# A change to a kernel

A Trainium2 kernel in Tile. Each change is traced through the code before it is run; then its result is given, and at the end why.

## The inputs

From the reference program:

~~~python
D_MODEL = 1024
BATCH = 1
SEQ = 1024
DEPTH = 1
CHUNK = 64
WIDTH_A = D_MODEL // 2
HEAD_DIM_A = 128
N_HEADS_A = WIDTH_A // HEAD_DIM_A
CONV_K = 4
WIDTH_B = D_MODEL - WIDTH_A
HEAD_DIM_B = 64
N_HEADS_B = WIDTH_B // HEAD_DIM_B
IDX_HEADS = 8
IDX_DIM = 64
TOPK_KEYS_MAX = 256
Q_BLOCK = 128
REL_BUCKETS = 32
REL_MAX_DIST = 1024
N_EXPERTS = 32
TOP_K = 4
D_FF_EXPERT = 1024
SWIGLU_ALPHA = 1.702
SWIGLU_LIMIT = 7.0
MOE_BLOCK = 128
EPS = 1e-6
IN_SPLITS = (3 * WIDTH_A, WIDTH_A, N_HEADS_A, N_HEADS_A, 3 * WIDTH_B, IDX_HEADS * IDX_DIM, IDX_DIM, IDX_HEADS)
D_IN = 3 * WIDTH_A + WIDTH_A + 2 * N_HEADS_A + 3 * WIDTH_B + IDX_HEADS * IDX_DIM + IDX_DIM + IDX_HEADS
kernel_name = "hybrid_gdn_dsa_moe_block"
_drawn_inputs = setup_inputs
def setup_inputs(seed: int = 0) -> dict:
    key = jax.random.key(seed)
    ks = jax.random.split(key, 24)
    f32 = jnp.float32
    nrm = lambda k, shape, s: jax.random.normal(k, shape, f32) * s
    D = D_MODEL
    return {
        'x': nrm(ks[0], (BATCH, SEQ, D), 1.0),
        'c': nrm(ks[1], (BATCH, D), 1.0),
        'rel_bias': nrm(ks[2], (REL_BUCKETS, N_HEADS_B), 0.5),
        'mod_w': nrm(ks[3], (DEPTH, D, 6 * D), 0.5 * D ** -0.5),
        'mod_b': nrm(ks[4], (DEPTH, 6 * D), 0.02),
        'norm_mix_w': 1.0 + nrm(ks[5], (DEPTH, D), 0.02),
        'norm_ffn_w': 1.0 + nrm(ks[6], (DEPTH, D), 0.02),
        'w_in': nrm(ks[7], (DEPTH, D, D_IN), D ** -0.5),
        'conv_w': nrm(ks[8], (DEPTH, CONV_K, 3 * WIDTH_A), 0.5),
        'a_log': jnp.log(jax.random.uniform(ks[9], (DEPTH, N_HEADS_A), f32, 1.0, 16.0)),
        'dt_bias': nrm(ks[10], (DEPTH, N_HEADS_A), 0.1),
        'gdn_norm_w': 1.0 + nrm(ks[11], (DEPTH, HEAD_DIM_A), 0.02),
        'q_norm_w': 1.0 + nrm(ks[12], (DEPTH, HEAD_DIM_B), 0.02),
        'k_norm_w': 1.0 + nrm(ks[13], (DEPTH, HEAD_DIM_B), 0.02),
        'w_out': nrm(ks[14], (DEPTH, D, D), D ** -0.5),
        'router_w': nrm(ks[15], (DEPTH, D, N_EXPERTS), D ** -0.5),
        'router_b': nrm(ks[16], (DEPTH, N_EXPERTS), 0.01),
        'w1': nrm(ks[17], (DEPTH, N_EXPERTS, D, 2 * D_FF_EXPERT), D ** -0.5),
        'b1': nrm(ks[18], (DEPTH, N_EXPERTS, 2 * D_FF_EXPERT), 0.02),
        'w2': nrm(ks[19], (DEPTH, N_EXPERTS, D_FF_EXPERT, D), D_FF_EXPERT ** -0.5),
        'b2': nrm(ks[20], (DEPTH, N_EXPERTS, D), 0.02),
    }
def setup_inputs(seed=0):
    import zlib
    import numpy as np
    out = dict(_drawn_inputs(seed))
    spreads = {}
    factors = {'rel_bias': 3.423,
     'norm_mix_w': 5.654,
     'norm_ffn_w': 12.367,
     'a_log': 3.345,
     'dt_bias': 8.0,
     'gdn_norm_w': 8.0,
     'q_norm_w': 8.0,
     'k_norm_w': 8.0,
     'router_b': 27.218,
     'b1': 27.709,
     'b2': 64.0}
    for name, (base, spread) in spreads.items():
        noise = np.random.default_rng([zlib.crc32(name.encode()), seed]).standard_normal(out[name].shape)
        drawn = base * np.exp(spread * noise) if base else spread * noise
        out[name] = __import__('jax').numpy.asarray(drawn.astype(out[name].dtype))
    for name, factor in factors.items():
        out[name] = (out[name] * factor).astype(out[name].dtype)
    return out
~~~

## The kernel

This version passes the check below. Parts that the changes do not touch are left out, as marked.

~~~python
import math
from contextlib import ExitStack
import ml_dtypes
import numpy as np
import concourse.bass as bass
import concourse.tile as tile
from concourse import mybir
from concourse.masks import make_identity
F32 = mybir.dt.float32
F32R = mybir.dt.float32r
BF = mybir.dt.bfloat16
I32 = mybir.dt.int32
AF = mybir.ActivationFunctionType
ALU = mybir.AluOpType
AX = mybir.AxisListType
PSUM = bass.MemoryType.PSUM
DRAM = bass.MemoryType.DRAM
P = 128
T = 1024
D = 1024
NT = T // P
KD = D // P
NH_A = 4
NH_B = 8
NE = 32
# ... lines 26 to 29 left out
ALPHA = 1.702
ITER = 12
STOP = None
LAG2 = 2
# ... lines 34 to 43 stand in the diff
def prepare(x, c, rel_bias, mod_w, mod_b, norm_mix_w, norm_ffn_w, w_in, conv_w, a_log, dt_bias,
            gdn_norm_w, q_norm_w, k_norm_w, w_out, router_w, router_b, w1, b1, w2, b2):
    f = lambda t: np.ascontiguousarray(np.asarray(t))
    A = {}
    A['x'] = f(x).reshape(T, D)
# ... lines 49 to 93 left out
        same = (r >> (k + 1)) == (c >> (k + 1))
# ... lines 95 to 97 left out
def bcast_rows(ap, n, off=0, parts=P):
    return bass.AP(tensor=ap.tensor, offset=ap.offset + off, ap=[[0, parts], [1, n]])
def mix(*streams):
    st = [[iter(g), n, 0] for g, n in streams]
# ... lines 102 to 111 left out
    for _ in stream:
        pass
class K:
    def __init__(self, nc, tc, A, out, dbg):
        self.nc, self.tc, self.A, self.out, self.dbg = nc, tc, A, out, dbg
        self.es = ExitStack()
# ... lines 118 to 120 left out
    def build(self):
        nc, tc, A = self.nc, self.tc, self.A
        with ExitStack() as es:
            self.cp = cp = es.enter_context(tc.tile_pool(name="const", bufs=1))
            self.dr = es.enter_context(tc.tile_pool(name="dram", bufs=1, space=DRAM))
            self.ident = cp.tile([P, P], F32, name="ident")
# ... lines 127 to 134 left out
            self.dQK = dt("dQK", [8, P, T])
            self.dV = dt("dV", [T, 512])
            self.dM = dt("dM", [4, D])
# ... lines 138 to 144 stand in the diff
                    self.lin = self.mp.tile([P, NT, 32], F32, name="lin")
                    self.masks = [self.mp.tile([P, P * (i + 1)], BF, name=f"mask{i}") for i in range(NT)]
                    em.enter_context(self.phase1())
                    yp = es.enter_context(self.pool("yT"))
# ... lines 149 to 156 left out
    def pool(self, name, bufs=1, **kw):
        return self.tc.tile_pool(name=name, bufs=bufs, reuse_waits="tile", **kw)
    def split(self, raw, hi, lo):
        nc = self.nc
        nc.scalar.copy(hi, raw)
        nc.vector.tensor_tensor(lo, raw, hi, op=ALU.subtract)
    def mm3(self, ps, xh, xl, yh, yl, n=KD):
# ... lines 164 to 168 left out
    def phase1(self):
        nc, tc, A = self.nc, self.tc, self.A
        with ExitStack() as es:
# ... lines 172 to 200 left out
                ps = pmm.tile([P, 512], F32, name="mm")
# ... lines 202 to 223 left out
                r = raw.tile([P, KD, 256], F32, name="raw")
                nc.sync.dma_start(r[:, :, :n], src)
                wh = wp.tile([P, KD, 256], F32R, name="wh")
                wl = wp.tile([P, KD, 256], F32R, name="wl")
# ... lines 228 to 251 left out
                ps = pmm.tile([P, 512], F32, name="mm")
# ... lines 253 to 258 left out
                ps = pmm.tile([P, 512], F32, name="mm")
# ... lines 260 to 265 left out
            sm = kp.tile([P, T], F32, name="narrow")
# ... lines 267 to 269 left out
                    ps = pmm.tile([P, 512], F32, name="mm")
# ... lines 271 to 287 left out
            pl = pmm.tile([P, 512], F32, name="mm")
# ... lines 289 to 345 left out
                    ps = pmm.tile([P, 512], F32, name="mm")
# ... lines 347 to 350 left out
            def square(sq, u, *rest):
# ... lines 352 to 357 left out
                waiting.append((sh, sl) + rest)
# ... lines 359 to 479 left out
        nc.vector.tensor_scalar(v, ss, scale, EPS, op0=ALU.mult, op1=ALU.add)
        nc.vector.tensor_scalar(y, v.bitcast(I32), 1, None, op0=ALU.logical_shift_right)
# ... lines 482 to 500 left out
    def topk(self, sc, st):
        nc, tc = self.nc, self.tc
        NB = 6
        lo, mx, dl, mid, cnt, half, ex, up, need = (st.tile([P, NB], F32, name=n, bufs=1) for n in
                                                    ("lo", "mx", "dl", "mid", "cnt", "half", "ex", "up", "need"))
# ... lines 506 to 515 left out
        def count(b, at):
            nc.vector.tensor_scalar(one()[:, :P * (b + 1)], sc[b], at[:, b - 2:b - 1], 0.0, op0=ALU.is_ge, op1=ALU.add,
                                    accum_out=cnt[:, b - 2:b - 1])
# ... lines 519 to 584 left out
        nc.vector.tensor_reduce(exm, self.ex, axis=AX.X, op=ALU.max)
# ... lines 586 to 599 left out
        nc, tc, A = self.nc, self.tc, self.A
# ... lines 601 to 607 left out
                bank = lambda: self.pg.tile([P, 512], F32, name="mm")
# ... lines 609 to 624 left out
        nc, A = self.nc, self.A
# ... lines 626 to 646 left out
        nc.scalar.activation(e, t, AF.Exp, scale=-1.0)
# ... lines 648 to 650 left out
        same = gp.tile([P, NT, NH_A], I32, name="gsame")
        nc.vector.tensor_scalar(same, u, 0.0, None, op0=ALU.is_equal)
# ... lines 653 to 665 left out
        blk = gp.tile([P, P], F32, name="gblk")
# ... lines 667 to 671 left out
        self.blk = blk
        nc.gpsimd.affine_select(cum, blk, pattern=[[1, P]], compare_op=ALU.is_ge, fill=0.0, base=0, channel_multiplier=-1)
        nc.gpsimd.affine_select(one, blk, pattern=[[-1, P]], compare_op=ALU.is_gt, fill=0.0, base=0, channel_multiplier=1)
# ... lines 675 to 679 left out
        ps = psum.tile([P, 512], F32, name="mm")
# ... lines 681 to 688 left out
        pr = psum.tile([P, 512], F32, name="mm")
# ... lines 690 to 700 left out
        ps = psum.tile([P, 512], F32, name="mm")
# ... lines 702 to 722 left out
        nc.gpsimd.affine_select(self.id16, self.id16, pattern=[[1, 16], [-1, 16]], compare_op=ALU.not_equal, fill=1.0, base=0,
                                channel_multiplier=0)
    def turns(self, gp, name, shape, n, bufs):
        return (gp if n % bufs else self.ep).tile(shape, F32, name=f"{name}{n % bufs}", bufs=1)
    def gdn_pre(self, gp, n, d, bank):
        nc, ep = self.nc, self.ep
        h, half = divmod(n, 2)
# ... lines 730 to 732 left out
        if True:
# ... lines 734 to 789 left out
            WQ = self.turns(gp, "WQ", [P, 4, 2, P], n, 3)
# ... lines 791 to 794 left out
    def gdn_solve(self, gp, n, q):
        nc, A, pg = self.nc, self.A, self.pg
        (h, half), rr = divmod(n, 2), n % 2
        flat = lambda t: t.rearrange("p a b -> p (a b)")
        bank = lambda: pg.tile([P, 512], F32, name="mm")
# ... lines 800 to 807 left out
        src = self.dA[h, half]
# ... lines 809 to 823 left out
        if True:
# ... lines 825 to 845 left out
            U = big("U", 2)
# ... lines 847 to 860 left out
        h, half = divmod(n, 2)
        bank = lambda: pg.tile([P, 512], F32, name="mm")
# ... lines 863 to 898 left out
        h, half = divmod(n, 2)
# ... lines 900 to 912 left out
            ps = pg.tile([P, 512], F32, name="mm")
# ... lines 914 to 919 left out
        nc, A = self.nc, self.A
# ... lines 921 to 925 left out
        pair = self.pairs[j]
# ... lines 927 to 948 left out
        src = self.dT[2 * j + e]
        nc.sync.dma_start(Tb, bass.AP(tensor=src.tensor, offset=src.offset + 127, ap=[[TLEN - 1, P], [1, T]]))
        pair[e] = Sq, K2, Tb
        yield
    def dsa_values(self, dp, j):
        pair = self.pairs[j]
# ... lines 955 to 958 left out
    def dsa(self, dp):
# ... lines 960 to 962 left out
        behind = []
        turned = []
        blocks = [(h, b) for h in range(NH_B) for b in range(NT)]
# ... lines 966 to 968 left out
            L = dp.tile([P, T], F32, name="L", bufs=LAG + 2)
# ... lines 970 to 973 left out
        for at, (h, b) in enumerate(blocks + [(None, None)] * (LAG + LAG2)):
# ... lines 975 to 1000 left out
            if len(behind) == LAG or behind and h is None:
                pL = behind[0].pop("L")
                PT = []
                pb = behind[0]["b"]
                for j0 in range(0, pb + 1, 4):
                    nj = min(4, pb + 1 - j0)
                    ps = self.pt.tile([P, 512], F32, name="tr")
                    for t in range(nj):
                        nc.tensor.transpose(ps[:, t * P:(t + 1) * P], pL[:, (j0 + t) * P:(j0 + t + 1) * P], self.ident)
                    PT.append(dp.tile([P, 4, P], F32, name="PT", bufs=PTB))
# ... lines 1011 to 1013 left out
            if len(turned) > LAG2 or turned and h is None:
                PT, q = turned.pop(0)
                pj, pe, pb, pv, pyo, pr = (q[n] for n in ("j", "e", "b", "v", "yo", "r"))
                po = self.pt.tile([P, 512], F32, name="tr")
# ... lines 1018 to 1020 left out
                if pe == 1 and pb % 4 == 3:
                    ps = self.pt.tile([P, 512], F32, name="tr")
                    for t in range(4):
                        nc.tensor.transpose(ps[:, t * P:(t + 1) * P], pyo[:, pb - 3 + t].rearrange("p e d -> p (e d)"), self.ident)
                    nc.scalar.copy(self.yT[:, 4 + pj, P * (pb - 3):P * (pb + 1)], ps)
            if h is not None:
                behind.append(dict(j=j, e=e, b=b, v=v, yo=yo, L=L, r=mx[:, 4:5]))
# ... lines 1028 to 1047 stand in the diff
            pmm = es.enter_context(self.pool("p3mm", 2, space=PSUM))
            pbig = es.enter_context(self.pool("p3big", 2, space=PSUM))
            self.rings()
            wo = list(zip(self.hi, self.lo))
            wo += [tuple(hp.tile([P, 2, 512], F32R, name=f"{n}{i}") for n in ("wohi", "wolo")) for i in range(NW, 8)]
# ... lines 1053 to 1058 left out
            it32 = hp.tile([P, NE], F32, name="it32")
            nc.gpsimd.iota(it32, pattern=[[1, NE]], base=0, channel_multiplier=0, allow_small_or_imprecise_dtypes=True)
            before = hp.tile([P, P], BF, name="before")
            onesb = hp.tile([P, P], BF, name="onesb")
# ... lines 1063 to 1068 stand in the diff
                c = slice(i * P, (i + 1) * P)
                yh = st.tile([P, KD, P], F32R, name="yh")
                yl = st.tile([P, KD, P], F32R, name="yl")
                self.split(self.yT[:, :, c], yh, yl)
# ... lines 1073 to 1084 left out
            nf = st.tile([P, D], F32, name="x2", bufs=3)
# ... lines 1086 to 1088 left out
            self.g2b = g2b = self.wp.tile([P, D], F32, name="g2b")
# ... lines 1090 to 1092 left out
            c0 = hp.tile([P, NE], F32, name="c0")
# ... lines 1094 to 1099 left out
                pg = pmm.tile([P, 512], F32, name="x2T")
# ... lines 1101 to 1106 left out
                    pb = pmm.tile([P, 512], F32, name="x2T")
# ... lines 1108 to 1111 left out
            for i in range(NT):
# ... lines 1113 to 1120 left out
                if i == 0:
                    nc.scalar.dma_start(g2b, bcast_rows(self.dM, D, 3 * D))
                    b2f = st.tile([P, D], F32, name="x2", bufs=3)[:96]
# ... lines 1124 to 1128 left out
                    pc = pmm.tile([P, 512], F32, name="mm")
                    for k in range(KD):
                        nc.tensor.matmul(pc[:, :NE], cT[:, 0, k:k + 1].to_broadcast([P, P]), rw[:, k], start=(k == 0), stop=(k == KD - 1))
                    nc.vector.tensor_tensor(c0, c0, pc[:, :NE], op=ALU.add)
                    rws = hp.tile([P, KD, NE], F32, name="rws")
                    nc.gpsimd.tensor_tensor(rws, rw, cT[:, 1, :, None].to_broadcast([P, KD, NE]), op=ALU.mult)
# ... lines 1135 to 1141 stand in the diff
                top = ExitStack()
                if i == NT - 1:
                    top.enter_context(tc.high_priority(200))
                x2 = st.tile([P, D], F32, name="x2", bufs=3)
                hT = st.tile([P, KD, P], F32, name="hT2", bufs=1)
                for q in range(2):
# ... lines 1148 to 1150 left out
                    pt = pmm.tile([P, 512], F32, name="x2T")
# ... lines 1152 to 1168 left out
                pl = pmm.tile([P, 512], F32, name="mm")
# ... lines 1170 to 1175 left out
                i8 = st.tile([P, 8], mybir.dt.uint32, name="ri8")
                nc.vector.max(m8, lg)
# ... lines 1178 to 1184 stand in the diff
                nc.vector.tensor_reduce(M, E4.rearrange("p k n -> p n k"), axis=AX.X, op=ALU.add)
                Mb = st.tile([P, NE], BF, name="rMb")
                nc.vector.tensor_copy(Mb, M)
                pp_ = pmm.tile([P, 512], F32, name="mm")
                nc.tensor.matmul(pp_[:, :NE], before, Mb, start=True, stop=False)
                nc.tensor.matmul(pp_[:, :NE], onesb, mtot, start=False, stop=True)
                mt = st.tile([P, NE], BF, name="mtot2")
                nc.vector.tensor_tensor(mt, mtot, Mb, op=ALU.add)
                mtot = mt
# ... lines 1194 to 1223 stand in the diff
    def rings(self):
        wp = self.wp
        self.lo = [wp.tile([P, 2, 512], F32R, name=f"lo{i}") for i in range(2)]
        self.raw = [wp.tile([P, 4, 512], F32, name=f"raw{i}") for i in range(4)]
        self.hi = [wp.tile([P, 2, 512], F32R, name=f"hi{i}") for i in range(NW)]
        self.lo += [wp.tile([P, 2, 512], F32R, name=f"lo{i}") for i in range(2, NW)]
# ... lines 1230 to 1233 left out
    def moe_consts(self, st):
        nc, A, wp = self.nc, self.A, self.wp
        nc.gpsimd.tensor_scalar(self.g2b, self.g2b, 1.0 / ALPHA, None, op0=ALU.mult)
        self.bias = wp.tile([P, 1024], F32R, name="bias")
        self.sel = wp.tile([P, 2, NE], F32R, name="sel")
        for c in range(4):
            b = st.tile([P, 256], F32, name="braw", bufs=1)
            s = slice(256 * c, 256 * c + 256)
            for r in range(4):
                c0 = 1024 * (r // 2) + 256 * c
# ... lines 1244 to 1248 left out
        sel = st.tile([P, 2, NE], F32, name="selr", bufs=1)
# ... lines 1250 to 1253 left out
        self.c7 = wp.tile([P, 2], F32, name="c7")
        nc.gpsimd.memset(self.c7[:, 0:1], 7.0)
        nc.gpsimd.memset(self.c7[:, 1:2], 7.0 * ALPHA)
    def split_ring(self, g):
# ... lines 1258 to 1403 stand in the diff
            pt = self.ptr.tile([P, 512], F32, name="tr")
            for k in range(4):
                nc.tensor.transpose(pt[:, k * P:(k + 1) * P], xg[:, (4 * q + k) * P:(4 * q + k + 1) * P], self.ident)
            p4 = pt.rearrange("p (a b) -> p a b", a=4)
            nc.scalar.copy(xT[:, 0, 4 * q:4 * q + 4], p4)
            nc.vector.tensor_tensor(xT[:, 1, 4 * q:4 * q + 4], p4, xT[:, 0, 4 * q:4 * q + 4], op=ALU.subtract)
    def transpose_half(self, xg, xT):
        nc = self.nc
        pt = self.ptr.tile([P, 512], F32, name="tr")
        for k in range(KD):
            nc.tensor.transpose(pt[:, k * 64:(k + 1) * 64], xg[0:64, k * P:(k + 1) * P], self.ident[0:64, 0:64])
# ... lines 1415 to 1508 stand in the diff
    import concourse.tile as _tile
    from concourse import mybir as _mybir
# ... lines 1511 to 1521 left out
~~~

## The check

Each version is built for the chip and then run in the instruction-level simulator with its race detector on. The run must end, and the outputs must be finite and agree with the reference within bounds. A version can fail by a data race, a semaphore race, a deadlock, NaN or inf, wrong values, a read of memory that it has not written, or a refusal by the build. The simulator fills memory that was never written with NaN and refuses most reads of bytes that still belong to an earlier tile. Tile gives a tile its slot at its first write; tiles of one tag take their slots in the order in which the code first writes them, while other ready work may be reordered; a deadlock over slots is found when the kernel is built. The race detector takes semaphore waits and drains, with what follows from them, as order. Queue order serves between TensorE's matmuls and transposes, except in the row-tile case below; on another engine it does not order a compute instruction's write after an earlier compute instruction's read, whatever the distance. It also counts as data races, when nothing orders them, two engines on one PSUM bank and 32-partition quadrant, reads included; two matmuls from different row tiles of one tiling mode into one bank and quadrant; and two Pool instructions in which different Q7 cores both read or both write the same 16 partitions, the cores being counted from each operand's start partition. A wait on an engine's compute instruction covers its earlier compute instructions. Most reads of SBUF or PSUM bytes last written under another tensor's name are refused, padding included.

## Change 1, to the kernel above

~~~diff
--- before.py
+++ after.py
@@ -34,10 +34,9 @@
 PTB = 5
 LAG = 1
 ROWS = T + P
-NI = 4
 NS = 12
 KEEP = 1
-NR, NW, LOOK = 10, 5, 4
+NR, NW, LOOK = 10, 7, 5
 def col_order():
     qkv_a, z, b, a, qkv_b, qi, ki, wi = np.split(np.arange(4176), np.cumsum([1536, 512, 4, 4, 1536, 512, 64]))
     return qkv_a, z, b, a, qkv_b, qi, ki, wi
@@ -138,7 +137,8 @@
             self.dS = dt("dS", [24, T])
             self.dRQ = dt("dRQ", [24, T])
             self.dGC = dt("dGC", [NH_A, T])
-            self.dH = dt("dH", [ROWS, D])
+            self.dH = dt("dH", [T, D])
+            self.dL = dt("dL", [P * NE * 8, 2], I32)
             if True:
                 with ExitStack() as em:
                     self.mp = em.enter_context(self.pool("mixc", side="right"))
@@ -1028,20 +1028,9 @@
             yield
     def phase3(self):
         nc, tc, A, pp = self.nc, self.tc, self.A, self.pp
-        self.posm = pp.tile([P, NT, NE], F32, name="posm")
-        self.R = R = pp.tile([P, NT, NE, 6], BF, name="R")
-        self.slot = pp.tile([P, 256], BF, name="slot")
-        self.pidx = pp.tile([P, 2], F32, name="pidx")
         self.cnt = pp.tile([P, NE], I32, name="cnt")
-        self.ga = [[pp.tile([P, 1], F32, name=f"ga{b}{i}") for i in range(NI)] for b in range(2)]
-        self.ix = [[pp.tile([P, 1], I32, name=f"ix{b}{i}") for i in range(NI)] for b in range(2)]
-        nc.gpsimd.iota(self.slot, pattern=[[1, 256]], base=0, channel_multiplier=0, allow_small_or_imprecise_dtypes=True)
-        nc.gpsimd.iota(self.pidx[:, 0:1], pattern=[[0, 1]], base=T, channel_multiplier=1, allow_small_or_imprecise_dtypes=True)
-        nc.gpsimd.iota(self.pidx[:, 1:2], pattern=[[0, 1]], base=0, channel_multiplier=-1, allow_small_or_imprecise_dtypes=True)
-        nc.gpsimd.memset(R[:, :, :, 2], 1.0)
-        for i in range(NT):
-            nc.gpsimd.memset(R[:, i, :, 0], float(i * P - T))
-            nc.gpsimd.iota(R[:, i, :, 1], pattern=[[0, NE]], base=0, channel_multiplier=1, allow_small_or_imprecise_dtypes=True)
+        self.ga0 = pp.tile([P, 1], F32, name="ga0")
+        self.ix0 = pp.tile([P, 1], I32, name="ix0")
         with ExitStack() as es:
             hp = es.enter_context(self.pool("p3h", 1))
             st = es.enter_context(self.pool("p3s", 2))
@@ -1063,6 +1052,23 @@
             nc.gpsimd.memset(onesb, 1.0)
             nc.gpsimd.affine_select(before, onesb, pattern=[[1, P]], compare_op=ALU.is_gt, fill=0.0, base=0, channel_multiplier=-1)
             oh0 = hp.tile([P, NT, P], BF, name="oh0")
+            pos0 = hp.tile([P, NT], F32, name="pos0")
+            R0 = hp.tile([P, NT, 6], BF, name="R0")
+            slot = hp.tile([P, P], BF, name="slot")
+            pidx = hp.tile([P, 2], F32, name="pidx")
+            tok = hp.tile([P, NT], I32, name="tok")
+            nc.gpsimd.iota(slot, pattern=[[1, P]], base=0, channel_multiplier=0, allow_small_or_imprecise_dtypes=True)
+            nc.gpsimd.iota(pidx[:, 0:1], pattern=[[0, 1]], base=T, channel_multiplier=1, allow_small_or_imprecise_dtypes=True)
+            nc.gpsimd.iota(pidx[:, 1:2], pattern=[[0, 1]], base=0, channel_multiplier=-1, allow_small_or_imprecise_dtypes=True)
+            nc.gpsimd.iota(tok, pattern=[[P, NT]], base=0, channel_multiplier=1)
+            nc.gpsimd.memset(R0[:, :, 2], 1.0)
+            for i in range(NT):
+                nc.gpsimd.memset(R0[:, i, 0:1], float(i * P - T))
+                nc.gpsimd.iota(R0[:, i, 1:2], pattern=[[0, 1]], base=0, channel_multiplier=1, allow_small_or_imprecise_dtypes=True)
+            free = st.tile([P, D], F32, name="x2", bufs=3).bitcast(I32)[:, 0:16 * NE].rearrange("p (e c) -> p e c", c=2)
+            nc.gpsimd.iota(free[:, :, 0], pattern=[[0, NE * 8]], base=T, channel_multiplier=1)
+            nc.gpsimd.memset(free[:, :, 1], 0)
+            nc.gpsimd.dma_start(self.dL.rearrange("(p e) c -> p e c", p=P), free)
             mtot = hp.tile([P, NE], BF, name="mtot")
             nc.gpsimd.memset(mtot, 0.0)
             def project(i):
@@ -1135,7 +1141,6 @@
                 if i == 2:
                     zrow = st.tile([P, D], F32, name="x2", bufs=3)
                     nc.gpsimd.memset(zrow, 0.0)
-                    nc.gpsimd.dma_start(self.dH[T:ROWS], zrow)
                     nc.gpsimd.dma_start(self.out[T:ROWS], zrow)
                 if i == 3:
                     self.moe_consts(st)
@@ -1178,7 +1183,7 @@
                 nc.vector.max_index(i8, m8, lg)
                 f8 = st.tile([P, 4], F32, name="rf8")
                 nc.vector.tensor_copy(f8, i8[:, 0:4])
-                E4 = st.tile([P, 4, NE], F32, name="rE4", bufs=1)
+                E4 = st.tile([P, 4, NE], F32, name="rE4", bufs=2)
                 nc.vector.tensor_tensor(E4, it32[:, None, :].to_broadcast([P, 4, NE]), f8[:, :, None].to_broadcast([P, 4, NE]),
                                         op=ALU.is_equal)
                 M = st.tile([P, NE], F32, name="rM", bufs=1)
@@ -1194,30 +1199,54 @@
                 gt = st.tile([P, 6], F32, name="rgt")
                 nc.vector.tensor_scalar(gt[:, 4:5], m8[:, 0:1], -1.0, None, op0=ALU.mult)
                 nc.scalar.activation(gt[:, 0:4], m8[:, 0:4], AF.Exp, bias=gt[:, 4:5], accum_out=gt[:, 5:6])
-                E = st.tile([P, NE], F32, name="rE", bufs=1)
-                nc.vector.scalar_tensor_tensor(E, pp_[:, :NE], 1.0, M, op0=ALU.add, op1=ALU.mult)
-                nc.vector.tensor_scalar(self.posm[:, i], E, -1.0, None, op0=ALU.add)
-                self.placed = nc.vector.tensor_scalar(oh0[:, i], self.slot[:, :P], self.posm[:, i, 0:1], None, op0=ALU.is_equal)
+                E = st.tile([P, 1], F32, name="rE", bufs=1)
+                nc.vector.scalar_tensor_tensor(E, pp_[:, 0:1], 1.0, M[:, 0:1], op0=ALU.add, op1=ALU.mult)
+                nc.vector.tensor_scalar(pos0[:, i:i + 1], E, -1.0, None, op0=ALU.add)
+                self.placed = nc.vector.tensor_scalar(oh0[:, i], slot, pos0[:, i:i + 1], None, op0=ALU.is_equal)
                 nc.vector.reciprocal(gt[:, 5:6], gt[:, 5:6])
-                nc.vector.tensor_scalar(gt[:, 0:4], gt[:, 0:4], gt[:, 5:6], None, op0=ALU.mult)
-                nc.vector.tensor_tensor(E4, E4, gt[:, 0:4, None].to_broadcast([P, 4, NE]), op=ALU.mult)
+                pair = st.tile([P, 4, 2], I32, name="pair", bufs=3)
+                gates = pair.bitcast(F32)[:, :, 1]
+                nc.vector.tensor_scalar(gates, gt[:, 0:4], gt[:, 5:6], None, op0=ALU.mult)
+                Eg = st.tile([P, 4, NE], F32, name="rE4", bufs=2)
+                nc.vector.tensor_tensor(Eg, E4, gates[:, :, None].to_broadcast([P, 4, NE]), op=ALU.mult)
                 G3 = st.tile([P, 3, NE], F32, name="rG", bufs=3)
-                G = G3[:, 0]
-                nc.vector.tensor_reduce(G, E4.rearrange("p k n -> p n k"), axis=AX.X, op=ALU.add)
+                nc.vector.tensor_reduce(G3[:, 0], Eg.rearrange("p k n -> p n k"), axis=AX.X, op=ALU.add)
+                rest = st.tile([P, 1], F32, name="rest", bufs=1)
+                G = G3[:, 0, 0:1]
+                for k in range(3):
+                    nc.vector.tensor_copy(R0[:, i, 3 + k:4 + k], G)
+                    if k < 2:
+                        nc.vector.tensor_tensor(rest, G, R0[:, i, 3 + k:4 + k], op=ALU.subtract)
+                        G = rest
+                nc.vector.tensor_copy(pair[:, :, 0], tok[:, i:i + 1].to_broadcast([P, 4]))
+                pos = st.tile([P, 2, 4], F32, name="rpos", bufs=1)
+                high = st.tile([P, 4], I32, name="rhigh", bufs=1)
+                dest = st.tile([P, 4], I32, name="rdest", bufs=3)
+                nc.vector.tensor_tensor(E4, E4, pp_[:, None, :NE].to_broadcast([P, 4, NE]), op=ALU.mult)
+                nc.vector.tensor_reduce(pos[:, 0], E4, axis=AX.X, op=ALU.add)
+                nc.vector.tensor_copy(high, pos[:, 0])
+                nc.vector.tensor_scalar(high, high, 7, None, op0=ALU.logical_shift_right)
+                nc.vector.tensor_scalar(f8, f8, 8.0, None, op0=ALU.mult)
+                nc.vector.scalar_tensor_tensor(pos[:, 1], pos[:, 0], 256.0, f8, op0=ALU.mult, op1=ALU.add)
+                nc.vector.scalar_tensor_tensor(dest, high, -32767.0, pos[:, 1], op0=ALU.mult, op1=ALU.add)
                 nc.vector.tensor_copy(G3[:, 1:3], G3[:, 0:1].to_broadcast([P, 2, NE]))
-                rest = st.tile([P, NE], F32, name="rest", bufs=1)
-                for k in range(3):
-                    nc.vector.tensor_copy(R[:, i, :, 3 + k], G)
-                    if k < 2:
-                        nc.vector.tensor_tensor(rest, G, R[:, i, :, 3 + k], op=ALU.subtract)
-                        G = rest
+                def enter(pair=pair, dest=dest):
+                    for k in range(4):
+                        nc.gpsimd.indirect_dma_start(out=self.dL[:, :], out_offset=bass.IndirectOffsetOnAxis(ap=dest[:, k:k + 1], axis=0),
+                                                     in_=pair[:, k], in_offset=None)
+                if i < NT - 1:
+                    enter()
                 behind.append((i, x2, G3))
             pc = pmm.tile([P, 512], F32, name="x2T")
             nc.tensor.matmul(pc[:, :NE], onesb, mtot, start=True, stop=True)
             nc.vector.tensor_copy(self.cnt, pc[:, :NE])
             self.dump('cnt', lambda d: d[:, :], self.cnt)
             self.st = st
-            self.slots(self.posm[:, :, 0], R[:, :, 0], [(self.ga[0][0], self.ix[0][0])], oh0=oh0, eng=nc.vector, pool=(pmm, "x2T"))
+            self.slots(oh0, R0, pidx, pmm)
+            self.xg = [pp.tile([P, D], F32, name="xg0")]
+            nc.vector.memset(self.xg[0], 0.0)
+            self.gather(self.xg[0], self.ix0)
+            enter()
             with tc.issue_after(self.found[0].ins), tc.issue_after(self.found[1].ins):
                 for t in behind:
                     finish(*t)
@@ -1258,146 +1287,145 @@
         self.split(self.raw[g // 2 % NR][:, 2 * (g % 2):2 * (g % 2) + 2], self.hi[g % NW], self.lo[g % NW])
     def phase4(self):
         nc, tc, A, pp = self.nc, self.tc, self.A, self.pp
+        ET = mybir.EngineType
         with ExitStack() as es:
             wp = es.enter_context(self.pool("moe_x"))
-            self.st = st = es.enter_context(self.pool("moe_s", 2))
-            self.pmm = es.enter_context(self.pool("moe_mm", 5, space=PSUM))
-            self.ptr = es.enter_context(self.pool("moe_tr", 3, space=PSUM))
+            self.st = st = es.enter_context(self.pool("moe_s", 1))
+            self.pb = [es.enter_context(self.pool(f"moe_m{b}", 3, space=PSUM)) for b in range(2)]
+            self.ptr = es.enter_context(self.pool("moe_tr", 2, space=PSUM))
             self.raw += [wp.tile([P, 4, 512], F32, name=f"raw{i}") for i in range(8, NR)]
             for g in range(8, NR):
                 fetched = self.fetch(g)
-            self.xg = [[wp.tile([P, D], F32, name=f"xg{b}{i}") for i in range(2 - b)] for b in range(2)]
-            self.xT = [wp.tile([P, 2, KD, P], F32R, name=f"xT{i}") for i in range(2)]
+            self.L = wp.tile([P, NE, 8, 2], I32, name="L")
+            nc.gpsimd.dma_start(self.L, self.dL.rearrange("(p e b) c -> p e b c", p=P, e=NE))
+            self.xT = wp.tile([P, 2, KD, P], F32R, name="xT")
             self.y0 = wp.tile([P, D], F32, name="y0")
+            self.xg.append(wp.tile([P, D], F32, name="xg1"))
+            nc.gpsimd.memset(self.xg[1], 0.0)
             self.selh = wp.tile([P, 2, P], F32R, name="selh")
             nc.gpsimd.memset(self.selh.bitcast(F32), 0.0)
+            cf = st.tile([P, NE], F32, name="cf")
+            pf = st.tile([P, NE], F32, name="pf")
+            path = wp.tile([P, NE], I32, name="path")
+            nc.vector.tensor_copy(cf, self.cnt)
+            nc.vector.tensor_scalar(pf, cf, P + 0.5, None, op0=ALU.is_ge)
+            nc.vector.tensor_scalar(cf, cf, P + 64.5, None, op0=ALU.is_ge)
+            nc.vector.tensor_tensor(path, pf, cf, op=ALU.add)
             def split(g):
                 if g < 2 * NE * NS:
                     self.split_ring(g)
                     if g % 2:
                         self.fetch(g // 2 + NR)
-            def first(e):
+            gates = self.L.bitcast(F32)
+            ix = lambda b, e: self.L[:, e, b, 0:1] if b or e else self.ix0
+            ga = lambda b, e: gates[:, e, b, 1:2] if b or e else self.ga0
+            def gather(b, e):
                 if e < NE:
-                    self.slots(self.posm[:, :, e], self.R[:, :, e], [(self.ga[b][e % NI], self.ix[b][e % NI]) for b in range(2)])
-                    self.gather(self.xg[0][e % 2], self.ix[0][e % NI])
-            counts = {}
-            def count(e):
-                if e not in counts:
-                    counts[e] = nc.values_load(self.cnt[0:1, e:e + 1], min_val=0, max_val=T)
-                return counts[e]
-            def more(e):
-                if e < NE:
-                    with tc.If(count(e) > P):
-                        self.gather(self.xg[1][0], self.ix[1][e % NI])
-            def turn(e):
-                if e < NE:
-                    self.transpose_x(self.xg[0][e % 2], self.xT[e % 2])
-            lists = lambda e: [(self.ga[b][e % NI], self.ix[b][e % NI]) for b in range(2)]
-            self.gather(self.xg[0][0], self.ix[0][0])
+                    self.gather(self.xg[b], ix(b, e))
+            def path_of(e):
+                return [nc.values_load(path[0:1, e:e + 1], engines=on, min_val=0, max_val=2)
+                        for on in ((ET.PE,), (ET.PE, ET.Activation, ET.DVE), (ET.Pool,))]
             with tc.issue_after(self.found[1].ins), tc.issue_after(fetched.ins):
                 for g in range(LOOK):
                     split(g)
-            turn(0)
-            with tc.If(count(0) > P):
-                self.slots(self.posm[:, :, 0], self.R[:, :, 0], lists(0)[1:], off=P, eng=nc.vector)
-                self.gather(self.xg[1][0], self.ix[1][0])
+            self.transpose_x(self.xg[0], self.xT)
+            gather(0, 1)
+            gather(1, 0)
+            paths = path_of(0)
             for e in range(NE):
-                v = count(e)
-                if e + 1 < NE:
-                    count(e + 1)
-                def ahead(c):
-                    if c == 2:
-                        first(e + 2)
-                    elif c == 0 and e == 0:
-                        first(1)
-                        more(1)
-                def body(second):
-                    blocks = [(P, self.xT[e % 2], self.ga[0][e % NI], self.ix[0][e % NI],
-                               lambda h: self.sel[:, h, e:e + 1].to_broadcast([P, P]), self.y0)]
-                    if second:
-                        xT = st.tile([P, 2, KD, P], F32R, name="xT1", bufs=1)
-                        if second == P:
-                            self.transpose_x(self.xg[1][0], xT)
-                            pick = blocks[0][4]
-                        else:
-                            xT = xT.rearrange("p a b c -> p (a b) c")[:, 0:KD]
-                            self.transpose_half(self.xg[1][0], xT)
-                            for h in range(2):
-                                nc.scalar.copy(self.selh[:, h, 0:64], self.sel[:, h, e:e + 1].to_broadcast([P, 64]))
-                            pick = lambda h: self.selh[:, h]
-                        blocks.append((second, xT, self.ga[1][e % NI], self.ix[1][e % NI], pick, st.tile([P, D], F32, name="y1", bufs=1)))
-                    if e:
-                        more(e + 1)
-                    self.expert(blocks, lambda g: (self.hi[(2 * e * NS + g) % NW], self.lo[(2 * e * NS + g) % NW]),
-                                lambda g: split(2 * e * NS + g + LOOK), ahead, lambda: turn(e + 1))
-                with tc.If(v > P) as some:
-                    with tc.If(v > P + 64) as many:
-                        body(P)
-                    with many.Else():
-                        body(64)
-                with some.Else():
-                    body(0)
-            cm = st.tile([P, 1], I32, name="cm", bufs=1)
-            cf = st.tile([P, NE], F32, name="cf", bufs=1)
+                alone, together, pool = paths
+                paths = path_of(e + 1) if e + 1 < NE else None
+                pick = lambda h: self.sel[:, h, e:e + 1].to_broadcast([P, P])
+                wt = lambda g: (self.hi[(2 * e * NS + g) % NW], self.lo[(2 * e * NS + g) % NW])
+                first = Block(self, 0, P, self.xg[0], self.xT, pick, ga(0, e), self.y0)
+                y1 = st.tile([P, D], F32, name="y1")
+                xT1 = st.tile([P, 2, KD, P], F32R, name="xT1")
+                both = Block(self, 1, P, self.xg[1], xT1, pick, ga(1, e), y1)
+                half = both.half(lambda h: self.selh[:, h])
+                for s in range(NS):
+                    for part in range(2):
+                        split(2 * (e * NS + s) + part + LOOK)
+                    if s == 2:
+                        gather(1, e + 1)
+                    if s == 10 and e + 1 < NE:
+                        self.transpose_x(self.xg[0], self.xT)
+                        gather(0, e + 2)
+                    first.room(s)
+                    both.room(s)
+                    half.same(both)
+                    first.piece(s, wt)
+                    first.behind(s)
+                    value = together if s in (0, 1, 3, 5, 7, 9, 11) else alone
+                    with tc.If(value > 0):
+                        with tc.If(value > 1) as many:
+                            if s == 0:
+                                self.transpose_x(self.xg[1], xT1)
+                            both.piece(s, wt)
+                            both.behind(s)
+                        with many.Else():
+                            if s == 0:
+                                self.transpose_half(self.xg[1], half.X)
+                                for h in range(2):
+                                    nc.scalar.copy(self.selh[:, h, 0:64], self.sel[:, h, e:e + 1].to_broadcast([P, 64]))
+                            half.piece(s, wt)
+                            half.behind(s)
+                self.add_rows(self.y0, ix(0, e), P)
+                with tc.If(pool > 0):
+                    self.add_rows(y1, ix(1, e), P)
+            cm = st.tile([P, 1], I32, name="cm")
+            cf = st.tile([P, NE], F32, name="cf")
             nc.vector.tensor_copy(cf, self.cnt)
             nc.vector.tensor_reduce(cf[:, 0:1], cf, axis=AX.X, op=ALU.max)
             nc.vector.tensor_copy(cm, cf[:, 0:1])
             vm = nc.values_load(cm[0:1, 0:1], min_val=0, max_val=T)
-            pcol = st.tile([P, NT], F32, name="pcol", bufs=1)
-            rcol = st.tile([P, NT, 6], BF, name="rcol", bufs=1)
-            bcol = st.tile([P, 2], F32R, name="bcol", bufs=1)
-            ccol = st.tile([P, 1], I32, name="ccol", bufs=1)
+            bcol = st.tile([P, 2], F32R, name="bcol")
+            ccol = st.tile([P, 1], I32, name="ccol")
+            lcol = st.tile([P, 8, 2], I32, name="lcol")
             with tc.If(vm > 2 * P):
                 with tc.For_i(0, NE, 1) as e:
                     nc.vector.tensor_copy(ccol, self.cnt[:, bass.ds(e, 1)])
-                    nc.vector.tensor_copy(pcol, self.posm[:, :, bass.ds(e, 1)].rearrange("p a b -> p (a b)"))
-                    nc.vector.tensor_copy(rcol, self.R[:, :, bass.ds(e, 1), :].rearrange("p a b c -> p a (b c)"))
+                    nc.vector.tensor_copy(lcol, self.L[:, bass.ds(e, 1)].rearrange("p a b c -> p (a b) c"))
                     nc.vector.tensor_copy(bcol, self.sel.bitcast(F32)[:, :, bass.ds(e, 1)].rearrange("p a b -> p (a b)"))
                     v = nc.values_load(ccol[0:1, 0:1], min_val=0, max_val=T)
                     for b in range(2, NT):
                         with tc.If(v > b * P):
-                            nc.vector.tensor_scalar(pcol, pcol, -float(2 * P if b == 2 else P), None, op0=ALU.add)
-                            ga, ix, xg, xT = self.ga[0][0], self.ix[0][0], self.xg[0][0], self.xT[0]
-                            self.slots(pcol, rcol, [(ga, ix)])
-                            self.gather(xg, ix)
-                            self.transpose_x(xg, xT)
+                            self.gather(self.xg[0], lcol[:, b, 0:1])
+                            self.transpose_x(self.xg[0], self.xT)
                             def load(g):
                                 s = g // 2
-                                if g % 2 == 0:
-                                    src = A['w1'][bass.ds(e, 1), s] if s < 8 else A['w2'][bass.ds(e, 1), s - 8]
-                                    nc.sync.dma_start(self.raw[s % NR], src.rearrange("o p k c -> p (o k) c"))
-                                self.split_ring(g)
+                                if g < 2 * NS:
+                                    if g % 2 == 0:
+                                        src = A['w1'][bass.ds(e, 1), s] if s < 8 else A['w2'][bass.ds(e, 1), s - 8]
+                                        nc.sync.dma_start(self.raw[s % NR], src.rearrange("o p k c -> p (o k) c"))
+                                    self.split_ring(g)
                             for g in range(LOOK):
                                 load(g)
-                            self.expert([(P, xT, ga, ix, lambda h: bcol[:, h:h + 1].to_broadcast([P, P]), self.y0)],
-                                        lambda g: (self.hi[g % NW], self.lo[g % NW]),
-                                        lambda g: load(g + LOOK) if g + LOOK < 2 * NS else None, lambda c: None, lambda: None)
-    def slots(self, posm, R, out, off=0, oh0=None, eng=None, pool=None):
+                            blk = Block(self, 0, P, self.xg[0], self.xT, lambda h: bcol[:, h:h + 1].to_broadcast([P, P]),
+                                        lcol.bitcast(F32)[:, b, 1:2], self.y0)
+                            for s in range(NS):
+                                for part in range(2):
+                                    load(2 * s + part + LOOK)
+                                blk.room(s)
+                                blk.piece(s, lambda g: (self.hi[g % NW], self.lo[g % NW]))
+                                blk.behind(s)
+                            self.add_rows(self.y0, lcol[:, b, 0:1], P)
+    def slots(self, oh, R, pidx, pool):
         nc, st = self.nc, self.st
-        eng = eng or nc.gpsimd
-        nb = len(out)
-        pool, name = pool or (self.ptr, "tr")
-        po = [pool.tile([P, 512], F32, name=name) for _ in out]
+        po = pool.tile([P, 512], F32, name="x2T")
         for i in range(NT):
-            if oh0 is None:
-                oh = st.tile([P, 2 * P], BF, name="oh", bufs=NT)
-                eng.tensor_scalar(oh[:, :nb * P], self.slot[:, off:off + nb * P], posm[:, i:i + 1], None, op0=ALU.is_equal)
-            else:
-                oh = oh0[:, i]
-            for b in range(nb):
-                mm = nc.tensor.matmul(po[b][:, 0:6], oh[:, b * P:(b + 1) * P], R[:, i], start=(i == 0), stop=(i == NT - 1))
-        s6 = st.tile([P, 2, 8], F32, name="s6")
-        for b in range(nb):
-            nc.scalar.copy(s6[:, b, 0:6], po[b][:, 0:6])
-        for b, (ga, ix) in enumerate(out):
-            t = s6[:, b]
-            eng.tensor_scalar(t[:, 6:7], t[:, 2:3], self.pidx[:, 1:2], self.pidx[:, 0:1], op0=ALU.mult, op1=ALU.add)
-            eng.tensor_scalar(ix, t[:, 0:1], t[:, 1:2], t[:, 6:7], op0=ALU.add, op1=ALU.add)
-            last = eng.tensor_scalar(ga, t[:, 3:4], t[:, 4:5], t[:, 5:6], op0=ALU.add, op1=ALU.add)
+            mm = nc.tensor.matmul(po[:, 0:6], oh[:, i], R[:, i], start=(i == 0), stop=(i == NT - 1))
+        t = st.tile([P, 8], F32, name="s6")
+        nc.scalar.copy(t[:, 0:6], po[:, 0:6])
+        nc.vector.tensor_scalar(t[:, 6:7], t[:, 2:3], pidx[:, 1:2], pidx[:, 0:1], op0=ALU.mult, op1=ALU.add)
+        nc.vector.tensor_scalar(self.ix0, t[:, 0:1], t[:, 1:2], t[:, 6:7], op0=ALU.add, op1=ALU.add)
+        last = nc.vector.tensor_scalar(self.ga0, t[:, 3:4], t[:, 4:5], t[:, 5:6], op0=ALU.add, op1=ALU.add)
         self.found = mm, last
     def gather(self, xg, ix):
         self.nc.gpsimd.indirect_dma_start(out=xg, out_offset=None, in_=self.dH[:, :],
-                                          in_offset=bass.IndirectOffsetOnAxis(ap=ix[:, :1], axis=0))
+                                          in_offset=bass.IndirectOffsetOnAxis(ap=ix, axis=0), bounds_check=T - 1, oob_is_err=False)
+    def add_rows(self, y, ix, z):
+        self.nc.gpsimd.indirect_dma_start(out=self.out[:, :], out_offset=bass.IndirectOffsetOnAxis(ap=ix[:z], axis=0),
+                                          in_=y[:z], in_offset=None, compute_op=ALU.add)
     def transpose_x(self, xg, xT):
         nc = self.nc
         for q in range(2):
@@ -1415,94 +1443,97 @@
         p8 = pt.rearrange("p (a b) -> p a b", a=KD)
         nc.scalar.copy(xT[:, :, 0:64], p8)
         nc.vector.tensor_tensor(xT[:, :, 64:128], p8, xT[:, :, 0:64], op=ALU.subtract)
-    def expert(self, blocks, wt, step, ahead, tail):
-        nc, st = self.nc, self.st
-        nb = range(len(blocks))
-        size = [b[0] for b in blocks]
-        act = {}
-        aT = [st.tile([P, 2, KD, P], F32R, name=f"aT{b}", bufs=1) for b in nb]
-        aT = [t if size[b] == P else t.rearrange("p a b c -> p (a b) c")[:, 0:KD] for b, t in enumerate(aT)]
-        def mms(b, ps, X, s, quarter, first, last):
-            wh, wl = wt(s)
-            mm = lambda l, r, start, stop: nc.tensor.matmul(ps, l, r, start=start, stop=stop, skip_group_check=True)
+class Block:
+    def __init__(self, k, b, z, xg, X, pick, ga, y):
+        self.k, self.b, self.z, self.X, self.pick, self.ga, self.y = k, b, z, X, pick, ga, y
+        self.ps, self.acts = None, {}
+        self.aT = k.st.tile([P, 2, KD, P], F32R, name=f"aT{b}")
+    def half(self, pick):
+        h = object.__new__(Block)
+        h.__dict__.update(self.__dict__)
+        narrow = lambda t: t.rearrange("p a b c -> p (a b) c")[:, 0:KD]
+        h.z, h.X, h.aT, h.pick = 64, narrow(self.X), narrow(self.aT), pick
+        return h
+    def same(self, other):
+        self.ps, self.acts = other.ps, other.acts
+    def room(self, s):
+        k = self.k
+        bank = lambda: k.pb[self.b].tile([P, 512], F32, name=f"m{self.b}")
+        if s < 8 and s % 2 == 0:
+            self.ps = bank()
+        elif s < 8:
+            self.acts[s // 2] = k.st.tile([P, 256], F32, name=f"act{self.b}", bufs=2)
+        elif s == 8:
+            self.ps = [bank()]
+        elif s == 9:
+            self.ps = self.ps + [bank()]
+    def piece(self, s, wt):
+        nc, z = self.k.nc, self.z
+        if s < 8:
+            ps, X, h = self.ps, self.X, s % 2
+            if h == 0:
+                c0 = 512 * (s // 2)
+                nc.tensor.matmul(ps, self.pick(c0 // 1024), self.k.bias[:, c0 % 1024:c0 % 1024 + 512], start=True, stop=False,
+                                 skip_group_check=True)
+            first = False
+        else:
+            ps, X, h = self.ps[s % 2], self.aT, (s - 8) // 2
+            first = h == 0
+        mm = lambda l, r, start, stop: nc.tensor.matmul(ps, l, r, start=start, stop=stop, skip_group_check=True)
+        for part in range(2):
+            wh, wl = wt(2 * s + part)
             for j in range(2):
-                k = 2 * quarter + j
-                begin, end = first and j == 0, last and j == 1
-                if size[b] == P:
+                k = 4 * h + 2 * part + j
+                begin, end = first and part == 0 and j == 0, h == 1 and part == 1 and j == 1
+                if z == P:
                     mm(X[:, 0, k], wh[:, j], begin, False)
                     mm(X[:, 0, k], wl[:, j], False, False)
                     mm(X[:, 1, k], wh[:, j], False, end)
                 else:
                     mm(X[:, k], wh[:, j], begin, False)
                     mm(X[:, k], wl[:, j], False, end)
-        def bank(b, c0):
-            ps = self.pmm.tile([P, 512], F32, name="mm")
-            h, c0 = divmod(c0, 1024)
-            nc.tensor.matmul(ps, blocks[b][4](h), self.bias[:, c0:c0 + 512], start=True, stop=False, skip_group_check=True)
+    def behind(self, s):
+        if s in (1, 3, 5, 7):
+            self.act(s // 2)
+        if s in (3, 5, 7, 9):
+            self.turn((s - 3) // 2)
+        if s == 11 or s == 10 and self.b == 0:
+            for q in range(2):
+                if self.b or q == s - 10:
+                    self.result(q)
+    def whole(self, ps):
+        k = self.k
+        if self.z == P:
             return ps
-        def whole(b, ps):
-            if size[b] == P:
-                return ps
-            u = st.tile([64, 512], F32, name="uh", bufs=1)
-            nc.scalar.copy(u, ps[64:128])
-            nc.vector.tensor_tensor(u, ps[0:64], u, op=ALU.add)
-            return u
-        def act_T(c):
-            for b in nb:
-                z = size[b]
-                pt = self.ptr.tile([P, 512], F32, name="tr")
-                for k in range(2):
-                    nc.tensor.transpose(pt[:, k * z:(k + 1) * z], act[c, b][:z, k * P:(k + 1) * P], self.ident[:z, :z])
-                p2 = pt[:, 0:2 * z].rearrange("p (a b) -> p a b", a=2)
-                k = slice(2 * c, 2 * c + 2)
-                hi, lo = (aT[b][:, 0, k], aT[b][:, 1, k]) if z == P else (aT[b][:, k, 0:64], aT[b][:, k, 64:128])
-                nc.scalar.copy(hi, p2)
-                nc.vector.tensor_tensor(lo, p2, hi, op=ALU.subtract)
-        for c in range(4):
-            ps = [bank(b, 512 * c) for b in nb]
-            for quarter in range(4):
-                step(4 * c + quarter)
-                for b in nb:
-                    mms(b, ps[b], blocks[b][1], 4 * c + quarter, quarter, False, quarter == 3)
-                if quarter == 1 and c > 1:
-                    act_T(c - 2)
-            for b in nb:
-                z = size[b]
-                u = whole(b, ps[b])
-                ug, ul = u[:, 0:256], u[:, 256:512]
-                a = st.tile([P, 256], F32, name=f"act{b}", bufs=2)
-                r = a[:z]
-                nc.scalar.activation(r, ug, AF.Relu, bias=self.c7[:z, 0:1], scale=-1.0)
-                nc.scalar.activation(r, r, AF.Silu, bias=self.c7[:z, 1:2], scale=-ALPHA)
-                nc.vector.tensor_scalar(ul, ul, 7.0, -7.0, op0=ALU.min, op1=ALU.max)
-                nc.vector.scalar_tensor_tensor(r, ul, 1.0, r, op0=ALU.add, op1=ALU.mult)
-                act[c, b] = a
-            ahead(c)
-        y = [b[5] for b in blocks]
-        ps = {}
-        for half in range(2):
-            for q in range(2):
-                s = 8 + 2 * half + q
-                if half == 0:
-                    ps[q] = [self.pmm.tile([P, 512], F32, name="mm") for b in nb]
-                for part in range(2):
-                    step(2 * s + part)
-                    for b in nb:
-                        mms(b, ps[q][b], aT[b], 2 * s + part, 2 * half + part, half + part == 0, half + part == 2)
-                if half == 1:
-                    for b in nb:
-                        z = size[b]
-                        c = slice(512 * q, 512 * q + 512)
-                        nc.vector.scalar_tensor_tensor(y[b][:z, c], whole(b, ps[q][b])[:z], blocks[b][2][:z], self.g2b[:z, c],
-                                                       op0=ALU.mult, op1=ALU.mult)
-                if s < 10:
-                    act_T(s - 6)
-                if s == 9:
-                    tail()
-        for b in nb:
-            z = size[b]
-            nc.gpsimd.indirect_dma_start(out=self.out[:, :], out_offset=bass.IndirectOffsetOnAxis(ap=blocks[b][3][:z, :1], axis=0),
-                                         in_=y[b][:z], in_offset=None, compute_op=ALU.add)
+        u = k.st.tile([64, 512], F32, name="uh")
+        k.nc.scalar.copy(u, ps[64:128])
+        k.nc.vector.tensor_tensor(u, ps[0:64], u, op=ALU.add)
+        return u
+    def act(self, c):
+        k, z = self.k, self.z
+        nc = k.nc
+        u = self.whole(self.ps)
+        ug, ul = u[:, 0:256], u[:, 256:512]
+        r = self.acts[c][:z]
+        nc.scalar.activation(r, ug, AF.Relu, bias=k.c7[:z, 0:1], scale=-1.0)
+        nc.scalar.activation(r, r, AF.Silu, bias=k.c7[:z, 1:2], scale=-ALPHA)
+        nc.vector.tensor_scalar(ul, ul, 7.0, -7.0, op0=ALU.min, op1=ALU.max)
+        nc.vector.scalar_tensor_tensor(r, ul, 1.0, r, op0=ALU.add, op1=ALU.mult)
+    def turn(self, c):
+        k, z, aT = self.k, self.z, self.aT
+        nc = k.nc
+        pt = k.ptr.tile([P, 512], F32, name="tr")
+        for j in range(2):
+            nc.tensor.transpose(pt[:, j * z:(j + 1) * z], self.acts[c][:z, j * P:(j + 1) * P], k.ident[:z, :z])
+        p2 = pt[:, 0:2 * z].rearrange("p (a b) -> p a b", a=2)
+        j = slice(2 * c, 2 * c + 2)
+        hi, lo = (aT[:, 0, j], aT[:, 1, j]) if z == P else (aT[:, j, 0:64], aT[:, j, 64:128])
+        nc.scalar.copy(hi, p2)
+        nc.vector.tensor_tensor(lo, p2, hi, op=ALU.subtract)
+    def result(self, q):
+        k, z = self.k, self.z
+        c = slice(512 * q, 512 * q + 512)
+        k.nc.vector.scalar_tensor_tensor(self.y[:z, c], self.whole(self.ps[q])[:z], self.ga[:z], k.g2b[:z, c], op0=ALU.mult, op1=ALU.mult)
 def kernel(**inputs):
     import numpy as _np
     import concourse.bacc as _bacc
~~~

### Trace

1. Hunks in order.
- Constants: `NI` goes; `NW` 5 to 7, `LOOK` 4 to 5.
- DRAM: `dH` shrinks to [T, D]; new `dL` [32768, 2] I32.
- phase3 head: `posm`, `R`, `slot`, `pidx`, lists leave `pp`; `ga0`, `ix0` added.
- p3h gains `pos0`, `R0`, `slot`, `pidx`, `tok`; `free` (tag x2) fills `dL`.
- The zero rows of `dH` are no longer written.
- `rE4` bufs 2.
- Routing: `pair`, `Eg`, `dest`, scatter `enter`; `xg0` in `pp`, memset, first gather.
- phase4: moe_s bufs 1; PSUM 3+3+2; `L`; one `xT`; `path`; per-step nested `If`; `add_rows`; overflow loop on `lcol`.
- `slots` reduced to expert 0; `gather` gets `bounds_check`.
- `expert` becomes class `Block`.

2. `dL` initialisation. `free` is 512 int32 per partition, viewed as [P, 256, 2]; column 0 gets T+p, column 1 gets 0. Row p·256+e of `dL` matches 32·8 = 256 rows per partition. Both writers are Pool instructions on the same start partition, and the DMA reads the tile as a tracked dependency. Empty slots point to row T+p with gate 0.

3. `dest`. With pos = Σ E4·pp_, high = pos>>7: pos·256 + 8e − 32767·high = (pos mod 128)·256 + 8e + high, since 128·256 − 32767 = 1. For pos=0, e=0: 0. For pos=200, e=5: 72·256+40+1 = 18473. For pos=1023, e=31: 32512+248+7 = 32767, the last row. The intermediate maximum 262136 is exact in fp32. The layout `(p e b) c` of `L` agrees. Indices inside one DMA are unique because (e, pos) is unique. `E4` is overwritten after `M` and `Eg` have read it; with bufs=2 both are live, one slot each. The `pp_` operand is the only PSUM input.

4. `enter()` after the loop is the closure for i=7, with `pair` and `dest` bound by default arguments; i=0..6 were entered in the loop. The load of `L` reads `dL` after all scatters as a dependency on the same DRAM tile. Expert 0 block 0 uses `ix0`, `ga0` from `slots`: empty slot gives t6 = T+p, filled gives (iP−T)+q+p_slot−p_slot... precisely t6 = T+p−p = T, so ix = iP+q. Correct.

5. Gather with rows ≥ T. `bounds_check=T - 1, oob_is_err=False` skips them; both `xg` tiles are memset to 0 first, so skipped rows hold zeros or an earlier expert's finite rows. `add_rows` into `out` at T+p stays inside ROWS, which `zrow` still zeroes, and gate 0 cancels those rows for a z=128 block.

6. Weight ring. At step s the code issues `split(2s+5)` and `split(2s+6)` before the pieces that read g=2s, 2s+1. Mod 7 these are slots g−2 and g−1, read at step s−1, including inside that step's `If`, which comes earlier in program order. s=0, e=0: initial 0..4, then 5, 6. Last: g<768 guards. The live span 2s..2s+6 is exactly 7 slots. `wo` takes 7 ring pairs plus one from `range(NW, 8)`.

7. Single `xT`, `xg`. `xT` is read for s<8 and rewritten at s=10 with expert e+1; `gather(0, e+2)` follows the transpose. `xg[1]` is transposed at s=0 and regathered at s=2. Each overwrite follows its last read in program order.

8. PSUM. 3+3+2 = 8 banks. Per block: a bank at s=0,2,4,6, then two live from s=8/9 to 11; three slots suffice. `turn(c)` at s=3,5,7,9 fills aT k=2c,2c+1; s=8,9 read k 0..3, s=10,11 read k 4..7, after turn(3) at s=9. `acts` bufs 2: acts[2] is written at s=5 after turn(0) at s=3. `result`: block 0 takes q=0 at s=10, q=1 at s=11; block 1 both at s=11, after the stop matmuls. `together` covers s in (0,1,3,5,7,9,11), the steps with ScalarE or VectorE work; the others hold matmuls only.

9. Tiles written only inside branches. `xT1`, `aT1`, `act1`, `m1`, `y1` are created outside the `If` and first written inside it, in either arm. The builder code that places slots and releases for such tiles is not printed; this remains a risk of refusal, without evidence in the printed lines.

10. SBUF. Growth: two more `hi` and `lo` tiles, 16 KiB per partition; `L` 2 KiB. Shrinkage: `R` 3 KiB, `posm` 1 KiB, one `xT` 8 KiB, one `xg` 4 KiB, `oh` 4 KiB in phase 4. In phase 3 two pairs move from p3h into `wp`, and `xg0` adds 4 KiB against about 4 KiB removed. The total cannot be formed.

11. Who writes `y1` before `self.add_rows(y1, ix(1, e), P)`? In the many arm `result` writes `self.y[:128]`. In the Else arm `half.z` is 64, so `scalar_tensor_tensor(self.y[:z, c], ...)` writes partitions 0..63 only. The old code read `y[b][:z]` with z=64; the new call passes `P` under `tc.If(pool > 0)`, which holds for both path 1 and path 2. So for an expert with 129..192 tokens the DMA reads `y1[64:128]`, 64 partitions × 4 KiB that this tile never wrote. No memset of `y1` exists. The tag y1 has bufs=1 and a new tile per expert, so those bytes are either never written, left from a phase-3 tile in reused SBUF, or left by an earlier expert's `y1`.

12. Is path 1 taken? 4096 assignments over 32 experts give a mean of 128. `router_b` has spread 0.27; `norm_ffn_w` near 12 makes token-dependent logits much larger, so counts scatter around 128, with per-expert offsets from the modulation. At least one expert must exceed 128 unless all are equal, and several in 129..192 are very likely. On the first such expert, unless a path-2 expert came before it, the upper partitions hold bytes under a foreign tile's name or none at all. The values would land in rows T+64..T+127, outside the compared output, so the fault shows only as the refused read; the check refuses such a read.

13. Remaining places. The overflow loop: `load` guards g<24, raw slot s%10 is rewritten at s=10 after splits 0,1; `lcol[:, b]` supplies index and gate. `tensor_copy` of I32 `lcol` copies the gate bit patterns too, and is reached only with more than 256 tokens for one expert and after the main loop. `values_load` of `path` for e+1 is read-only.

14. Weighing. The ring, index arithmetic and bank counts close. The partial write of `y1` followed by a 128-partition read is certain on every schedule once an expert has 129..192 tokens, which the inputs make very likely, and it comes before the overflow loop. A build refusal over branch-written tiles or space would come earlier but rests on unprinted code. The forecast is a read of unwritten or foreign bytes in `add_rows(y1, ...)`.

Verdict before the run: it reads memory that it has not written, or goes out of bounds (chance of passing: 24 in 100).

### Result

The version read memory that it had not written, or went out of bounds.

~~~text
RuntimeError: Attempt to read data for sbuf tensor y1_14233 (id: 1487) accessed memory that's potentially conflicting with
  - yh_9971 (line 1076, 
~~~

## Trying a fix

Step 11 found this fault: y1_14233 is the per-expert `y1`, and yh_9971 a phase-3 tile whose bytes show through; the message is cut there. A repair must pass to `add_rows` only the rows its path wrote, which leaves every write as it stands.

~~~diff
--- before.py
+++ after.py
@@ -1372,5 +1372,8 @@
                 self.add_rows(self.y0, ix(0, e), P)
                 with tc.If(pool > 0):
-                    self.add_rows(y1, ix(1, e), P)
+                    with tc.If(pool > 1) as wide:
+                        self.add_rows(y1, ix(1, e), P)
+                    with wide.Else():
+                        self.add_rows(y1, ix(1, e), 64)
             cm = st.tile([P, 1], I32, name="cm")
             cf = st.tile([P, NE], F32, name="cf")
~~~

Path 1 now sends rows 0 to 63, which `half.result` writes, and path 2 all 128. The first 64 slots of the second block hold every token of a count up to 192, so no row is lost. No space is added. The new risks are the nested branch on Pool and a race or value fault that the refused read hid; the old code nested its branches in the same way. Chance of passing: 77 in 100.

The patched version passed the check.

The run bears out the cause: with the row count matched to each path the check passes. Chip behaviour was not tested. The patch cures the fault and gives up only a single scatter call, for a nested branch on Pool. "A repair must pass to `add_rows` only the rows its path wrote" is too strong: writing `y1[64:128]` in the `Else` arm before the read would also supply it.

## Why change 1 failed

The rule comes from the check: most reads of bytes last written under another tensor's name are refused, and the scatter's read of `y1` here was one of them. In the passing kernel the scatter read `y[b][:z]`, exactly the partitions written.

By the code, slots 192 to 255 are empty for such an expert and keep index `T + p`, so the stale rows would have gone to padding rows 1088 to 1151 of `out`, likely outside the result.

The trace in hindsight. Step 11 decided it. One clause of step 12 is false: it exempts a case in which a path-2 expert came before, but that expert's `y1` is an earlier tile of its own, and the check refuses a read of its bytes as well.

Of step 11's alternatives the message points to a phase 3 tile in reused SBUF. The rest of step 12 was an estimate of expert counts from the input spreads; the result fits it, and its words "outside the compared output" rest on unprinted lines. The doubts of steps 9 and 10, both on left-out code, are settled: the build accepted branch-written tiles and the space. The `lcol` copy of step 13 stands unchanged in the patched version; no run shows whether that loop was entered.

To carry over. When a store or scatter is moved out of the branches that produce its source tile and given a fixed partition count, compare that count with what each branch writes. If one branch writes fewer partitions, find who wrote the rest under that tile's name before the first read.
